# A change to a kernel

A Trainium2 kernel in raw Bass. Each change is traced through the code before it is run; then its result is given, and at the end why.

## The inputs

From the reference program:

~~~python
D_MODEL = 1024
BATCH = 1
SEQ = 256
DEPTH = 1
DEC_BATCH = 1
DEC_SEQ = 512
PAST_LEN = 128
GRID_W = 64
D_MIX = D_MODEL
D_ATTN = D_MIX // 2
D_CONV = D_MIX - D_ATTN
HEAD_DIM = 64
N_HEADS = D_ATTN // HEAD_DIM
NA_ROWS_MAX = 8
NA_COLS = 16
CONV_WIDTH = 31
N_GROUPS = 4
EXPERTS_PER_GROUP = 8
N_EXPERTS = N_GROUPS * EXPERTS_PER_GROUP
TOP_K = 2
D_EXPERT = D_MODEL // 2
MOE_BLOCK = 128
EPS = 1e-6
D_IN = 3 * D_ATTN + 2 * D_CONV
kernel_name = 'hymba_natten_conformer_hmoe_encoder'
_drawn_inputs = setup_inputs
def setup_inputs(seed: int = 0) -> dict:
    key = jax.random.key(seed)
    ks = jax.random.split(key, 24)
    f32 = jnp.float32
    nrm = lambda k, s, sc: jax.random.normal(k, s, f32) * sc
    return {
        'x_prompt': nrm(ks[0], (BATCH, SEQ, D_MODEL), 1.0),
        'x_sample': nrm(ks[1], (DEC_BATCH, DEC_SEQ, D_MODEL), 1.0),
        'norm1_g': 1.0 + nrm(ks[2], (DEPTH, D_MODEL), 0.02),
        'w_in': nrm(ks[3], (DEPTH, D_MODEL, D_IN), D_MODEL ** -0.5),
        'rpb': nrm(ks[4], (DEPTH, N_HEADS, 2 * NA_ROWS_MAX - 1, 2 * NA_COLS - 1), 0.1),
        'attn_out_g': 1.0 + nrm(ks[5], (DEPTH, D_ATTN), 0.02),
        'conv_w': nrm(ks[6], (DEPTH, CONV_WIDTH, D_CONV), CONV_WIDTH ** -0.5),
        'conv_b': nrm(ks[7], (DEPTH, D_CONV), 0.02),
        'conv_ln_g': 1.0 + nrm(ks[8], (DEPTH, D_CONV), 0.02),
        'conv_ln_b': nrm(ks[9], (DEPTH, D_CONV), 0.02),
        'conv_out_g': 1.0 + nrm(ks[10], (DEPTH, D_CONV), 0.02),
        'w_out': nrm(ks[11], (DEPTH, D_MIX, D_MODEL), D_MIX ** -0.5),
        'norm2_g': 1.0 + nrm(ks[12], (DEPTH, D_MODEL), 0.02),
        'w_group': nrm(ks[13], (DEPTH, D_MODEL, N_GROUPS), D_MODEL ** -0.5),
        'b_group': nrm(ks[14], (DEPTH, N_GROUPS), 0.01),
        'w_expert': nrm(ks[15], (DEPTH, N_GROUPS, D_MODEL, EXPERTS_PER_GROUP), D_MODEL ** -0.5),
        'b_expert': nrm(ks[16], (DEPTH, N_GROUPS, EXPERTS_PER_GROUP), 0.01),
        'w_e_gate': nrm(ks[17], (DEPTH, N_EXPERTS, D_MODEL, D_EXPERT), D_MODEL ** -0.5),
        'w_e_up': nrm(ks[18], (DEPTH, N_EXPERTS, D_MODEL, D_EXPERT), D_MODEL ** -0.5),
        'w_e_down': nrm(ks[19], (DEPTH, N_EXPERTS, D_EXPERT, D_MODEL), D_EXPERT ** -0.5),
        'final_g': 1.0 + nrm(ks[20], (D_MODEL,), 0.02),
    }
def setup_inputs(seed=0):
    import zlib
    import numpy as np
    out = dict(_drawn_inputs(seed))
    spreads = {}
    factors = {'conv_ln_g': 2.76,
     'conv_out_g': 2.671,
     'b_group': 15.766,
     'b_expert': 15.764,
     'final_g': 8.711,
     'attn_out_g': 4.898,
     'conv_ln_b': 5.516,
     'norm2_g': 3.916}
    for name, (base, spread) in spreads.items():
        noise = np.random.default_rng([zlib.crc32(name.encode()), seed]).standard_normal(out[name].shape)
        drawn = base * np.exp(spread * noise) if base else spread * noise
        out[name] = __import__('jax').numpy.asarray(drawn.astype(out[name].dtype))
    for name, factor in factors.items():
        out[name] = (out[name] * factor).astype(out[name].dtype)
    return out
~~~

## The kernel

This version passes the check below. Parts that the changes do not touch are left out, as marked.

~~~python
from contextlib import ExitStack
import numpy as np
import concourse.bass as bass
from concourse import mybir
ALU = mybir.AluOpType
ACT = mybir.ActivationFunctionType
F32 = mybir.dt.float32
F32R = mybir.dt.float32r
I32 = mybir.dt.int32
U32 = mybir.dt.uint32
AX = mybir.AxisListType
P = 128
D = 1024
KD = D // P
GRID = 64
LS, LP = 512, 256
T = LS + LP
NT = T // P
NTS = LS // P
RS, RP = LS // GRID, LP // GRID
H, DH = 8, 64
DA = H * DH
JC = (D - DA) // P
TAPS = 31
HALO = TAPS // 2
# ... lines 26 to 31 left out
BLK = 64
MAXB = 2 * T // BLK + E
NR = G + E
MAXN = T // BLK
SLOTS8 = NT + 2
MAXPAIRS = (MAXB - 7) // 2
PLACES = [((0, 3, 1), E - 3, 1), ((8, 27, 3), 6, -1), ((9, 25, 3), 12, -1), ((7, 26, 3), 19, -1), ((3, 7, 1), 20, 1), ((27, 32, 1), 24, 1)]
AT_ONCE = 3
NB = MAXB + 2
# ... lines 41 to 54 left out
V_LG, V_LB, V_GO = V_CB + JC, V_CB + 2 * JC, V_CB + 3 * JC
# ... lines 56 to 58 left out
PAIRS = H // 2
ASLOTS = PAIRS * NT
EARLY_RUNS = tuple(2 * CHUNKS.index(("v", 1)) + sub for sub in range(2))
ZERO_FROM, ZERO_TILES = 4, 2 * NT
OUT_COLS = 512
OUT_CHUNKS = 2 * D // OUT_COLS
OUT = [(n, t) for n in range(OUT_CHUNKS - 2) for t in range(NT)]
OUT += [(n, t) for ts in ((0, 1), (2,), (3,), (4,), (5,)) for n in range(OUT_CHUNKS - 2, OUT_CHUNKS) for t in ts]
# ... lines 67 to 73 stand in the diff
    if kind == "conv":
        return 3 * DA + P * i + (0 if sub else D - DA)
    if kind == "qk":
        return P * i + DA * sub
    return 2 * DA + 2 * P * i + P * sub
HI_LO = [(0, 0), (0, 1), (1, 0)]
def groups_of(c):
    return NT if CHUNKS[c][0] == "v" else 4
def parts_of(c, g):
    return 4 if CHUNKS[c][0] != "v" and g % 2 == 0 else 2
COST = dict(part=1.42, narrow=1.47, ht=0.9, sc=0.65, tn=0.45, va=0.6, inv=1.42, mean=1.28, var=1.45, rows=1.5, ssc=1.45, asum=1.45,
            po=2.85, tnh=1.7, lgt=0.9,
            lo=1.24, tap=1.04, first=0.7, last=1.75, bias=1.5, sh=1.05, rinv=0.2, norm=1.05, alo=1.03, wlo=2.3, xc=0.97, rstd=0.2,
# ... lines 87 to 102 left out
    work, before = {}, {}
    def add(name, after, cost=None):
        work[name] = (COST[name[0]] if cost is None else cost, {d for d in after if d is not None})
    def in_line(name, after, cost=None, line=None):
        key = line or name[0]
        add(name, list(after) + [before.get(key)], cost)
        before[key] = name
# ... lines 110 to 195 left out
        after = [("wlo", n)]
# ... lines 197 to 224 left out
    for name, (_, after) in work.items():
# ... lines 226 to 229 left out
        engine, at = ENGINE[name[0]], 5.0 if name[0] == "strip" else 0.0
# ... lines 231 to 238 left out
        now, engine = min((max(free[e], min(waiting.values())), e) for e, waiting in ready.items() if waiting)
# ... lines 240 to 255 left out
    at, n = {}, 0
# ... lines 257 to 282 left out
def encoder(nc, x_prompt, x_sample, norm1, w_in, rpb, vectors, w_out, norm2, router_w, router_b,
# ... lines 284 to 294 left out
    with ExitStack() as ctx:
# ... lines 296 to 311 left out
        x = sb("x", [P, NT, D])[:]
# ... lines 313 to 319 left out
        ring = sb("ring", [P, 2, (2 * KD * F + KF * D)])[:]
        slot0, slot1 = ring[:, 0, :], ring[:, 1, :]
        MID = 2 * ZW + 2 * CW + JC * T + 4 * NV * 256
# ... lines 323 to 325 left out
        big = sb("big", [P, MID + NT * DA + 3 * D])
        mid, attn, scr = big[:, 0:MID], big[:, MID:MID + NT * DA], big[:, MID + NT * DA:]
# ... lines 328 to 336 left out
        n1 = mid[:, o + 2 * NV * 256:o + 2 * NV * 256 + D]
        attn_sq = mid[:, o:o + 3 * T].rearrange("p (b n) -> p b n", b=3)
        h2 = mid[:, 0:NT * D].rearrange("p (t d) -> p t d", t=NT)
        x2T = mid[:, NT * D:NT * D + 2 * D].rearrange("p (b k n) -> p b k n", b=2, k=KD)
        slot2_gu, slot2_dn = big[:, (NT + 2) * D:(NT + 2) * D + 2 * KD * F], big[:, 0:KF * D]
# ... lines 342 to 344 left out
        up_w = [g[:, KD * F:].rearrange("p (k f) -> p k f", k=KD) for g in gus]
        down_w = [d.rearrange("p (k d) -> p k d", k=KF) for d in dns]
        taken_at = [(slot2_gu if t < 4 else slot2_dn)[:, 2 * (t % 4) * D:2 * (t % 4 + 1) * D].rearrange("p (j d) -> p j d", j=2)
                    for t in range(NT)]
        FH = F // 2
        o = KF * D
        HD = D // 2
        xb2 = [big[:, o + HD * q:o + HD * (q + 1)] for q in range(2)]
# ... lines 353 to 358 stand in the diff
        junk = scr[:, 2 * D:3 * D]
        neg_s = scr[:, 0:512].rearrange("p (e n) -> p e n", e=2)
        prob = scr[:, 512:1536].rearrange("p (b e n) -> p b e n", b=2, e=2)
        probT = scr[:, 1536:2048].rearrange("p (e n) -> p e n", e=2)
        sig = scr[:, 2048:2048 + T]
        n2 = sb("n2", [P, D])
        fin_g = n2[:]
        spare = sb("spare", [P, D])
# ... lines 367 to 371 left out
        ident = sb("ident", [P, P])
# ... lines 373 to 394 left out
        o = NT * D
# ... lines 396 to 401 left out
        before = after(SLOTS8 * E)
# ... lines 403 to 405 left out
        both = spare[:, 2 * NT * BLK:2 * NT * BLK + SLOTS8 * E]
# ... lines 407 to 419 left out
        late_hot = junk[:, 0:T].rearrange("p (t n) -> p t n", t=NT)
        row_tokens = sb("row_tokens", [P, NB]); late_token = sb("late_token", [P, 1]); late_over = sb("late_over", [P, 1])
# ... lines 422 to 429 left out
        gate_of = [sb(f"gate_of{q}", [P, 1]) for q in range(2)]
        even = sb("even", [1, MAXPAIRS]); cnt2 = sb("cnt2", [1, 2])
        table = sb("table", [1, 4 * E + 2], I32)
        ps = ctx.enter_context(nc.psum_tensor("ps", [P, 8, 512], F32))
# ... lines 434 to 472 left out
        xt_ps, xt_ready, y_done, y_evac = sem("xt_ps"), sem("xt_ready"), sem("y_done"), sem("y_evac")
        xb_in, y_out = ([sem(f"{what}{q}") for q in range(2)] for what in ("xb_in", "y_out"))
        to_copied, gates_hot, gates_ps, gate_copied = (
            sem("to_copied"), sem("gates_hot"), sem("gates_ps"), sem("gate_copied"))
# ... lines 477 to 481 left out
        stored_added, xf_done = sem("stored_added"), sem("xf_done")
        tokens_out, late_copied, late_ready, late_y, late_done = (
            sem("tokens_out"), sem("late_copied"), sem("late_ready"), sem("late_y"), sem("late_done"))
# ... lines 485 to 496 left out
        def logits(pe, t):
# ... lines 498 to 500 left out
            for k in range(KD):
                mm = pe.matmul(ps[:, 6, t * NR:(t + 1) * NR], x2T[:, t % 2, k, :], wr[:, k, :],
                               start=(k == 0), stop=(k == KD - 1))
            mm.then_inc(lg_done, 1)
        @block.sync
        def _(sp):
# ... lines 507 to 512 left out
            for t in range(NT):
                sp.dma_start(x[:, t, :], rows_of(x_prompt, x_sample, t)).then_inc(x_in[t], 16)
                if t == 0:
                    sp.dma_start(n1, bass.AP(norm1.tensor, 0, [[0, P], [1, D]])).then_inc(n1_in, 16)
# ... lines 517 to 523 left out
            sp.dma_start(n2_column[:], bass.AP(norm2.tensor, 0, [[1, P], [P, KD]]), allow_slow_non_contiguous=True).then_inc(small_in, 16)
            sp.dma_start(br[:], bass.AP(router_b.tensor, 0, [[0, P], [1, NR]])).then_inc(small_in, 16)
            sp.dma_start(n2[:], bass.AP(norm2.tensor, 0, [[0, P], [1, D]])).then_inc(norms_in, 16)
# ... lines 527 to 542 left out
            def load_w_out(n):
                part, cols = n // 2, slice(n % 2 * OUT_COLS, (n % 2 + 1) * OUT_COLS)
# ... lines 545 to 568 left out
            def load(e, landed, to, w, ks):
                if w is w_down:
                    src = w[0, bass.ds(e, 1), ks.start * P:ks.stop * P, :].rearrange("e (p k) d -> p (e k) d", p=P)
                else:
                    src = w[0, bass.ds(e, 1)].rearrange("e (p k) f -> p (e k) f", p=P)[:, ks, :]
# ... lines 574 to 577 left out
            def load_expert(i, s):
                place = SLOTS * i + s
                e = sp.value_load(table[0:1, bass.ds(place + (3 * E + 2), 1)], min_val=0, max_val=E - 1)
                end = sp.value_load(table[0:1, bass.ds(place + (2 * E - SLOTS), 1)], min_val=1, max_val=MAXB)
# ... lines 582 to 585 left out
                sp.wait_ge(y_done, end)
# ... lines 587 to 607 left out
            sp.dma_start(fin_g, bass.AP(final_g.tensor, 0, [[0, P], [1, D]])).then_inc(norms_in, 16)
            sp.wait_ge(h2_out, 32 * NT)
            sp.wait_ge(x2t_done, NT)
            load_some(2, 2, 4, 6)
            sp.wait_ge(table_ready, 1)
            with sp.Fori(1, E // SLOTS) as i:
                for s in range(SLOTS):
                    load_expert(i, s)
            for place in range(E // SLOTS * SLOTS, E):
                load_expert(place // SLOTS, place % SLOTS)
# ... lines 618 to 624 stand in the diff
            for t in range(NT):
                sp.wait_ge(fin_done, t + 1)
                sp.dma_start(rows_of(y_prompt, y_sample, t), x[:, t, :]).then_inc(out_done, 16)
            sp.wait_ge(out_done, 16 * NT)
        @block.gpsimd
        def _(pool):
            n_link = [0]
# ... lines 632 to 635 left out
            link(nc.gpsimd.memset(ident[:], 0.0))
            link(nc.gpsimd.memset(tri[:], 0.0))
            nc.gpsimd.memset(half_neg[:], -0.5).then_inc(consts, 1)
            nc.gpsimd.affine_select(out=ident[:], in_=ident[:], compare_op=ALU.not_equal, fill=1.0, base=0,
# ... lines 640 to 647 left out
            link(nc.gpsimd.iota(thr[:], [[BLK, MAXN]], base=0, channel_multiplier=0, allow_small_or_imprecise_dtypes=True))
# ... lines 649 to 655 left out
            nc.gpsimd.iota(block_row[:], [[BLK, NB]], base=0, channel_multiplier=0,
# ... lines 657 to 663 left out
            nc.gpsimd.iota(key_first[:, 0:AT_ONCE], [[-BLK * MAXB, AT_ONCE]], base=-BLK * MAXB, channel_multiplier=0,
# ... lines 665 to 669 left out
            def root(out, in_, scale, ready, n):
# ... lines 671 to 708 left out
            def load_rows(b, q):
                nc.gpsimd.tensor_copy(idx_of[q][:], idx[:, bass.ds(b, 1)]).then_inc(idx_copied, 1)
# ... lines 711 to 718 left out
            def gate_column(b, q):
                nc.gpsimd.tensor_copy(gate_of[q][:], row_gates[:, bass.ds(b, 1)]).then_inc(gate_copied, 1)
            def store_rows(b, q):
                pool.wait_ge(y_evac, b + 2)
                pool.sem_inc(pool_passed, 1)
                nc.gpsimd.tensor_copy(to_of[q][:], idx[:, bass.ds(b, 1)]).then_inc(to_copied, 1)
                pool.wait_ge(to_copied, b + 1)
                pool.sem_inc(pool_passed, 1)
                pool.indirect_dma_start(
                    out=results, out_offset=bass.IndirectOffsetOnAxis(ap=to_of[q][:], axis=0), in_=yb2[q], in_offset=None,
                    bounds_check=4 * T - 1, oob_is_err=False).then_inc(y_out[q], 16)
# ... lines 730 to 735 left out
            pairs = pool.value_load(table[0:1, 3 * E:3 * E + 1], min_val=(E - 7) // 2, max_val=MAXPAIRS)
            rest = pool.value_load(table[0:1, 3 * E + 1:3 * E + 2], min_val=2, max_val=3)
            pool.wait_ge(idx_ready, 3)
            pool.wait_ge(y_evac, 1)
# ... lines 740 to 744 left out
            with pool.Fori(0, pairs) as i:
                for q in range(2):
                    store_rows(2 * i + q, q)
# ... lines 748 to 750 left out
            store_rows(2 * pairs, 0)
            gate_column(2 * pairs + 2, 0)
            pool.wait_ge(xb_copied, 2 * pairs + 3)
            load_rows(2 * pairs + 4, 0)
            store_rows(2 * pairs + 1, 1)
            gate_column(2 * pairs + 3, 1)
            pool.wait_ge(xb_copied, 2 * pairs + 5)
            load_rows(2 * pairs + 5, 0)
            store_rows(2 * pairs + 2, 0)
            gate_column(2 * pairs + 4, 0)
            store_rows(2 * pairs + 3, 1)
            with pool.Fori(1, rest) as j:
                pool.wait_ge(xb_copied, 2 * pairs + j + 5)
                load_rows(2 * pairs + j + 5, 0)
                store_rows(2 * pairs + j + 3, 0)
                gate_column(2 * pairs + j + 4, 0)
            gate_column(2 * pairs + rest + 4, 1)
# ... lines 768 to 781 stand in the diff
        @block.tensor
        def _(pe):
            pe.wait_ge(consts, CONSTS)
            def turn_h(t):
                pe.wait_ge(xs_ready, t + 1)
                if t >= 3:
                    pe.wait_ge(h_ready, t - 2)
                for k in range(KD):
                    mm = pe.transpose(ps[:, 2 + 2 * (t % 3) + k // 4, (k % 4) * P:(k % 4 + 1) * P],
                                      xs[:, t % 2, k * P:(k + 1) * P], ident[:])
                mm.then_inc(xps, 1)
            for t in range(4):
                turn_h(t)
            def win(c, g, q):
# ... lines 796 to 804 left out
                for k in range(q * KD // parts, (q + 1) * KD // parts):
                    for m, (hi_w, hi_h) in enumerate(HI_LO):
                        flags = dict(start=(k == 0 and m == 0), stop=(k == KD - 1 and m == 2))
                        if kind == "v":
                            mm = pe.matmul(ps[:, n % 2, 0:2 * P], hT[:, k // 4, hi_h, k % 4, g * P:(g + 1) * P],
                                           split_of(2 * c)[:, :, hi_w, k, :], **flags)
                        else:
                            sub, cols, size = columns(g)
                            mm = pe.matmul(ps[:, n % 2, 0:size], w_split[:, sub, hi_w, k, :], hT[:, k // 4, hi_h, k % 4, cols], **flags)
                if q == parts - 1:
                    mm.then_inc(win_done, 1)
            def scores(k):
# ... lines 817 to 821 left out
                for e in range(2):
                    half = slice(e * DH, (e + 1) * DH)
                    if t < NTS:
                        at = KEY_COLUMNS_AT[t]
                        keys = kT[half, j, 0:LS].rearrange("p (r c) -> p r c", c=GRID)[:, :, at:at + 256 // RS]
# ... lines 827 to 830 left out
            def turn(k):
# ... lines 832 to 834 left out
                for e in range(2):
                    for c in range(2):
                        mm = pe.transpose(ps[:, 4, (2 * e + c) * P:(2 * e + c + 1) * P], prob[:, k % 2, e, c * P:(c + 1) * P],
                                          ident[:])
                mm.then_inc(pt_done, 1)
            def columns_of(t):
                return 6 + t // 4, slice(t % 4 * P, (t % 4 + 1) * P)
            def values(k):
                j, t = divmod(k, NT)
                bank, cols = columns_of(t)
# ... lines 845 to 851 left out
                for c in range(2):
                    for e in range(2):
                        mm = pe.matmul(ps[e * DH:(e + 1) * DH, bank, cols],
                                       vals[:, VALUES_AT[t][c], (2 * j + e) * DH:(2 * j + e + 1) * DH],
                                       probT[:, e, c * P:(c + 1) * P], start=(c == 0), stop=(c == 1))
                mm.then_inc(o_done, 1)
            def inverse_sums(j):
                pe.wait_ge(rinv_ready, j + 1)
                pe.wait_ge(vout_done, 2 * j + 2)
                for t in range(NT):
                    bank, cols = (5, slice(t * P, (t + 1) * P)) if t < 4 else (7, slice((t - 2) * P, (t - 1) * P))
                    for e in range(2):
                        mm = pe.matmul(ps[e * DH:(e + 1) * DH, bank, cols], rinv[:, j % 2, e, t:t + 1].to_broadcast([P, DH]),
                                       ident[:], start=True, stop=True)
                mm.then_inc(inverse_done, 1)
            def by_token(bank, squares):
                for t in range(NT):
                    mm = pe.matmul(ps[:, bank, t:t + 1], squares[:, t * P:(t + 1) * P], ones[:, 0:1], start=True, stop=True)
# ... lines 870 to 887 left out
            def over_rows():
                pe.wait_ge(rootl, 1)
                for t in range(NT):
                    mm = pe.matmul(ps[:, t // 4, t % 4 * P:(t % 4 + 1) * P], rl[:, t:t + 1].to_broadcast([P, P]), ident[:],
                                   start=True, stop=True)
                mm.then_inc(rows_done, 1)
# ... lines 894 to 897 left out
            def out(g):
# ... lines 899 to 909 left out
                for k in range(JC):
                    for m, (hi_w, hi_m) in enumerate(HI_LO):
                        mm = pe.matmul(ps[:, OUT_BANK[g], :], mT[:, part, hi_m, k, t * P:(t + 1) * P],
                                       wo_split[n % 2][:, hi_w, k, :],
                                       start=(k == 0 and m == 0), stop=(k == JC - 1 and m == 2))
                mm.then_inc(wout_done, 1)
            def turn_x2(t):
# ... lines 917 to 921 left out
                bank = 4 * (1 - t % 2)
                for k in range(KD):
                    mm = pe.transpose(ps[:, bank + k // 4, (k % 4) * P:(k % 4 + 1) * P],
                                      x[:, t, k * P:(k + 1) * P], ident[:])
                mm.then_inc(x2t_done, 1)
# ... lines 927 to 975 left out
            pe.matmul(ps[:, 1, E:2 * E], column[:, 2:3].to_broadcast([E, P]), ident[0:E, 0:E], start=True, stop=True).then_inc(order_ps, 1)
            pe.matmul(ps[:, 3, E:2 * E], token[0:E, 0:1].to_broadcast([E, P]), at_place, start=True, stop=True).then_inc(order_ps, 1)
            stay_busy(14)
            for a in range(2 * NT):
                if a % NT == 0:
                    pe.wait_ge(onehot_ready, a // NT + 1)
                for half in range(2):
                    mm = pe.matmul(ps[half * BLK:(half + 1) * BLK, 5, 0:NB], row_hot[:, a, :], block_hot[:, a, :],
                                   start=(a == 0), stop=(a == 2 * NT - 1))
            mm.then_inc(idx_ps, 1)
            stay_busy(6)
            pe.wait_ge(gates_hot, 1)
            for a in range(2 * NT):
                for half in range(2):
                    mm = pe.matmul(ps[half * BLK:(half + 1) * BLK, 2, 0:NB], row_hot[:, a, :], block_hot[:, a, :],
                                   start=(a == 0), stop=(a == 2 * NT - 1))
            mm.then_inc(gates_ps, 1)
            stay_busy(4)
            def turn_rows():
                for k in range(KD // 2):
                    mm = pe.transpose(ps[:, 4, k * P:(k + 1) * P], xb[:, k * P:(k + 1) * P], ident[:])
                mm.then_inc(xt_ps, 1)
            def gate_up(s, target, q, h):
                fs = slice(h * FH, (h + 1) * FH)
                for k in range(q * KD // 2, (q + 1) * KD // 2):
# ... lines 1001 to 1005 left out
                    mm = pe.matmul(ps[BLK:2 * BLK, 6 * h + 1, 0:FH], xT[:, k % (KD // 2), q, :], up_w[s][:, k, fs],
                                   start=(k == 0), stop=(k == KD - 1))
                if q:
                    mm.then_inc(gu_done[h], 1)
                elif h:
                    mm.then_inc(gu_half, 1)
            def turn_hidden(b, h):
                pe.wait_ge(hb_ready[h], b + 1)
                pe.sem_inc(pe_passed, 1)
                for k in range(KF // 2):
                    mm = pe.transpose(ps[:, 5 * (1 - h), k * BLK:(k + 1) * BLK],
                                      hb[:, h * FH + k:(h + 1) * FH:2], ident[0:BLK, 0:BLK])
                mm.then_inc(ht_ps[h], 1)
            def expert_block(b, s, target):
                pe.wait_ge(xt_ready, b + 1)
                for q in range(2):
                    for h in range(2):
                        gate_up(s, target, q, h)
                turn_hidden(b, 0)
                pe.wait_ge(xb_copied, b + 2)
                pe.sem_inc(pe_passed, 1)
                turn_rows()
                turn_hidden(b, 1)
                pe.wait_ge(y_evac, b + 1)
                for k in range(KF):
                    if k % (KF // 2) == 0:
                        pe.wait_ge(ht_ready[k // (KF // 2)], b + 1)
                        pe.wait_ge(dn_in[s][k // (KF // 2)], target)
                    pe.matmul(ps[0:BLK, 2, :], hbT[:, k, :], down_w[s][:, k, 0:512], start=(k == 0), stop=(k == KF - 1))
                    mm = pe.matmul(ps[BLK:2 * BLK, 2, :], hbT[:, k, :], down_w[s][:, k, 512:1024],
                                   start=(k == 0), stop=(k == KF - 1))
                mm.then_inc(y_done, 1)
# ... lines 1038 to 1041 left out
            def expert(place, s, target):
                n = pe.value_load(table[0:1, bass.ds(place, 1)], min_val=1, max_val=MAXN)
                first = pe.value_load(table[0:1, bass.ds(place + E, 1)], min_val=0, max_val=MAXB - 1)
                with pe.Fori(0, n) as j:
                    expert_block(first + j, s, target)
            with pe.Fori(0, E // SLOTS) as i:
                for s in range(SLOTS):
                    expert(SLOTS * i + s, s, 16 * i + 16)
# ... lines 1050 to 1070 stand in the diff
        def _(act):
            def hi_of_run(run):
                act.wait_ge(win_in[run % 2], 16 * (run // 2 + 1))
                if run in EARLY_RUNS:
                    act.wait_ge(win_done, 1)
                elif run >= 2:
                    act.wait_ge(win_done, run_freed(run_before(run)))
                nc.scalar.activation(split_of(run)[:, run % 2, 0], w_raw[:, run % 2], ACT.Copy).then_inc(hi_done, 1)
            def hi_of_h(t):
                act.wait_ge(xps, t + 1)
                src = ps[:, 2 + 2 * (t % 3):4 + 2 * (t % 3), :].rearrange("p a (k n) -> p a k n", n=P)
                nc.scalar.activation(hT[:, :, 0, :, t * P:(t + 1) * P], src, ACT.Copy).then_inc(hhi_done, 1)
# ... lines 1083 to 1095 left out
            def write_strip(n):
# ... lines 1097 to 1099 left out
                src = bass.AP(rpb.tensor, (h * RPBROWS + first_row) * RPBW + RPBW // 2 + k0 - q0,
# ... lines 1101 to 1104 left out
            def take_out(c, g):
# ... lines 1106 to 1108 left out
                if kind == "conv":
                    _, cols, size = columns(g)
                    if g == 0 and i:
                        act.wait_ge(z_done, 2 * i)
                    nc.scalar.activation(sig[:, cols], ps[:, n % 2, 0:size], ACT.Sigmoid).then_inc(sig_ready, 1)
                elif kind == "qk":
                    sub, cols, size = columns(g)
                    if sub:
                        nc.scalar.activation(kT[:, i, cols].rearrange("p (r c) -> p c r", c=GRID),
                                             ps[:, n % 2, 0:size].rearrange("p (c r) -> p c r", c=GRID),
                                             ACT.Copy).then_inc(copy_done, 1)
                    else:
                        nc.scalar.activation(qT[:, i, cols], ps[:, n % 2, 0:size], ACT.Copy,
                                             scale=DH ** -0.5).then_inc(copy_done, 1)
                else:
# ... lines 1124 to 1130 left out
                    nc.scalar.activation(dst, src, ACT.Copy).then_inc(copy_done, 1)
# ... lines 1132 to 1142 left out
            def turned(k):
# ... lines 1144 to 1146 left out
                nc.scalar.activation(probT.rearrange("p e n -> p (e n)"), ps[:, 4, :], ACT.Copy).then_inc(ptc_done, 1)
            def values_out(j):
                for bank, cols in ((6, slice(0, 4 * P)), (7, slice(4 * P, T))):
                    act.wait_ge(o_done, NT * (j + 1))
                    nc.scalar.activation(attn[:, j, cols], ps[:, bank, 0:cols.stop - cols.start], ACT.Copy).then_inc(vout_done, 1)
            def hi_of_attention(j):
# ... lines 1153 to 1155 left out
                nc.scalar.activation(mT[:, 0, 0, j, :], attn[:, j, :], ACT.Copy,
                                     scale=vec[:, V_GO + j:V_GO + j + 1]).then_inc(ahi_done, 1)
# ... lines 1158 to 1170 left out
            def hi_of_conv(j):
                act.wait_ge(silu_done, j + 1)
                nc.scalar.activation(mT[:, 1, 0, j, :], conv_out[:, j, :], ACT.Copy,
                                     scale=vec[:, V_GO + JC + j:V_GO + JC + j + 1]).then_inc(chi_done, 1)
# ... lines 1175 to 1179 left out
            def hi_of_w_out(n):
# ... lines 1181 to 1185 left out
                nc.scalar.activation(wo_split[n % 2][:, 0], wo_raw[n % 2], ACT.Copy).then_inc(ohi_done, 1)
# ... lines 1187 to 1191 left out
            def turned_x2(t):
# ... lines 1193 to 1195 left out
                bank = 4 * (1 - t % 2)
                nc.scalar.activation(x2T[:, t % 2, :, :].rearrange("p k n -> p (k n)"),
                                     ps[:, bank:bank + 2, :].rearrange("p a b -> p (a b)"),
                                     ACT.Copy).then_inc(x2t_ready, 1)
# ... lines 1200 to 1232 left out
            act.wait_ge(dd_ready, 1)
            nc.scalar.activation(ex[:], dd[:], ACT.Exp).then_inc(ex_ready, 1)
            nc.scalar.activation(silu_first[:], half_neg[:, 0:1], ACT.Silu)
            act.wait_ge(gates_ps, 1)
            nc.scalar.activation(row_gates[:], ps[:, 2, 0:NB], ACT.Copy).then_inc(y_evac, 1)
            act.wait_ge(idx_ps, 1)
            nc.scalar.activation(row_tokens[:], ps[:, 5, 0:NB], ACT.Copy).then_inc(tokens_out, 1)
# ... lines 1240 to 1246 stand in the diff
                act.wait_ge(ht_ps[0], b + 1)
                nc.scalar.activation(hbT[:, 0:KF // 2, :].rearrange("p k n -> p (k n)"), ps[:, 5, 0:KF // 2 * BLK],
                                     ACT.Copy).then_inc(ht_ready[0], 1)
# ... lines 1250 to 1260 stand in the diff
                for q in range(2):
                    expert_block(2 * i + (q + 2), q, i + 1)
            for q in range(2):
# ... lines 1264 to 1271 stand in the diff
                    act.wait_ge(sqf, t)
                nc.scalar.activation(taken_at[t][:, 1, :], x[:, t, :], ACT.Square, accum_out=ssf[:, t:t + 1]).then_inc(sqf, 1)
        @block.vector
        def _(dve):
            n_link = [0]
            def link(ins):
                n_link[0] += 1
# ... lines 1279 to 1283 left out
            def scaled(t):
# ... lines 1285 to 1287 left out
                nc.vector.scalar_tensor_tensor(xs[:, t % 2, :], x[:, t, :], r1[:, t:t + 1], n1,
                                               ALU.mult, ALU.mult).then_inc(xs_ready, 1)
            def lo_of_h(t):
                dve.wait_ge(hhi_done, t + 1)
                src = ps[:, 2 + 2 * (t % 3):4 + 2 * (t % 3), :].rearrange("p a (k n) -> p a k n", n=P)
                cols = slice(t * P, (t + 1) * P)
                nc.vector.tensor_tensor(hT[:, :, 1, :, cols], src, fp32(hT[:, :, 0, :, cols]), ALU.subtract).then_inc(h_ready, 1)
# ... lines 1295 to 1307 left out
            def glu(c, g):
# ... lines 1309 to 1312 left out
                at, R, n, cols = (HALO + LS + HALO, RP, LP, slice(LS, T)) if g % 2 else (HALO, RS, LS, slice(0, LS))
                nc.vector.tensor_tensor(zpad[:, i % 2, at:at + n].rearrange("p (r c) -> p c r", c=GRID),
                                        ps[:, g % 2, 0:n].rearrange("p (c r) -> p c r", r=R),
                                        sig[:, cols].rearrange("p (c r) -> p c r", r=R), ALU.mult).then_inc(z_done, 1)
# ... lines 1317 to 1358 left out
            def heads_out(j):
                dve.wait_ge(inverse_done, j + 1)
                for bank, inv, cols in ((5, slice(0, 4 * P), slice(0, 4 * P)), (7, slice(2 * P, 4 * P), slice(4 * P, T))):
                    nc.vector.tensor_tensor(attn[:, j, cols], attn[:, j, cols], ps[:, bank, inv], ALU.mult).then_inc(attn_done, 1)
            def lo_of_attention(j):
                dve.wait_ge(ahi_done, j + 1)
                nc.vector.scalar_tensor_tensor(mT[:, 0, 1, j, :], attn[:, j, :], vec[:, V_GO + j:V_GO + j + 1],
                                               fp32(mT[:, 0, 0, j, :]), ALU.mult, ALU.subtract).then_inc(a_done, 1)
# ... lines 1367 to 1370 left out
            def centred(j):
                dve.wait_ge(mean_done, JC)
                total = ps[:, 0:2, :].rearrange("p a b -> p (a b)")[:, 0:T]
                nc.vector.scalar_tensor_tensor(conv_out[:, j, :], total, -1.0 / DA, conv_out[:, j, :],
                                               ALU.mult, ALU.add).then_inc(xc_done, 1)
# ... lines 1376 to 1380 left out
            def normed(j):
# ... lines 1382 to 1384 left out
                nc.vector.tensor_tensor(conv_out[:, j, :], conv_out[:, j, :], rstd, ALU.mult).then_inc(zn_done, 1)
            def lo_of_conv(j):
                dve.wait_ge(chi_done, j + 1)
                nc.vector.scalar_tensor_tensor(mT[:, 1, 1, j, :], conv_out[:, j, :],
                                               vec[:, V_GO + JC + j:V_GO + JC + j + 1], fp32(mT[:, 1, 0, j, :]),
                                               ALU.mult, ALU.subtract).then_inc(c_done, 1)
            def with_product(g):
                n, t = OUT[g]
                r, cols = (rc if n // 2 else ra), slice(n % 2 * OUT_COLS, (n % 2 + 1) * OUT_COLS)
# ... lines 1394 to 1402 left out
                nc.vector.scalar_tensor_tensor(x[:, t, cols], ps[:, OUT_BANK[g], :], r[:, t:t + 1], x[:, t, cols],
                                               ALU.mult, ALU.add).then_inc(x2_done, 1)
            def second_norm(t):
# ... lines 1406 to 1410 left out
                nc.vector.scalar_tensor_tensor(h2[:, t, :].rearrange("n (k p) -> n p k", k=KD),
                                               x[:, t, :].rearrange("n (p k) -> n p k", k=KD), r2[:, t:t + 1],
                                               n2[:].rearrange("n (p k) -> n p k", k=KD), ALU.mult, ALU.mult).then_inc(h2_ready, 1)
# ... lines 1414 to 1475 left out
            V.tensor_tensor(el, lg[:, :, G:].rearrange("p t (g e) -> p t g e", g=G), in_group, ALU.mult).then_inc(gd_ready, 1)
# ... lines 1477 to 1485 left out
            V.tensor_tensor_scan(before, again[:], both, 0.0, ALU.mult, ALU.add).then_inc(order_ready, 1)
# ... lines 1487 to 1493 left out
            own = ident[0:E, 0:E]
# ... lines 1495 to 1509 left out
            V.tensor_tensor_scan(from_place, onesr[0:E], at_place, 0.0, ALU.mult, ALU.add).then_inc(order_ready, 1)
# ... lines 1511 to 1527 left out
            for j in range(2):
# ... lines 1529 to 1533 left out
                V.tensor_tensor(block_hot[:, some], block_hot[:, some], token[:, some].unsqueeze(2).to_broadcast([P, NT, NB]),
                                ALU.mult).then_inc(onehot_ready, 1)
# ... lines 1536 to 1545 left out
            V.scalar_tensor_tensor(block_hot, block_hot, 0.0, gates[:].rearrange("p j t -> p (j t)").unsqueeze(2).to_broadcast(
                [P, 2 * NT, NB]), ALU.is_gt, ALU.mult).then_inc(gates_hot, 1)
            link(V.tensor_scalar(even[:], even[:], ends[0:1, E:], None, ALU.is_lt))
            link(V.tensor_reduce(cnt2[:, 0:1], even[:], AX.X, ALU.add))
            link(V.scalar_tensor_tensor(cnt2[:, 1:2], cnt2[:, 0:1], -2.0, ends[0:1, E:], ALU.mult, ALU.add))
# ... lines 1551 to 1554 left out
            pairs = dve.value_load(table[0:1, 3 * E:3 * E + 1], min_val=(E - 7) // 2, max_val=MAXPAIRS)
            rest = dve.value_load(table[0:1, 3 * E + 1:3 * E + 2], min_val=2, max_val=3)
# ... lines 1557 to 1563 left out
            def hidden(b):
                for h in range(2):
                    fs = slice(h * FH, (h + 1) * FH)
                    dve.wait_ge(sg_ready[h], b + 1)
                    nc.vector.tensor_tensor(hb[:, fs], ps[BLK:2 * BLK, 6 * h + 1, 0:FH], sG[:, fs],
                                            ALU.mult).then_inc(hb_ready[h], 1)
            def expert_block(b, next_q, landed):
                hidden(b)
                rows_in(b + 1)
                copy_rows(b + 2, next_q, landed)
            def with_stored(t, j):
# ... lines 1575 to 1577 left out
                nc.vector.tensor_tensor(x[:, t, :], x[:, t, :], taken_at[t][:, j, :], ALU.add).then_inc(stored_added, 1)
# ... lines 1579 to 1583 left out
            for q in range(2):
                expert_block(q, q, 2)
            with dve.Fori(0, pairs) as i:
                for q in range(2):
                    expert_block(2 * i + (q + 2), q, i + 3)
            for q in range(2):
                expert_block(2 * pairs + (q + 2), 0, pairs + (q + 3))
            with dve.Fori(1, rest) as j:
# ... lines 1592 to 1613 stand in the diff
                dve.wait_ge(rootf, t + 1)
                nc.vector.scalar_tensor_tensor(x[:, t, :], x[:, t, :], rf[:, t:t + 1], fin_g,
                                               ALU.mult, ALU.mult).then_inc(fin_done, 1)
            dve.wait_ge(norms_in, 32)
            for t in range(NT):
                for tile, j in LATER:
                    if tile == t:
                        with_stored(tile, j)
# ... lines 1622 to 1626 left out
def kernel(x_prompt, x_sample, norm1_g, w_in, rpb, attn_out_g, conv_w, conv_b, conv_ln_g, conv_ln_b, conv_out_g,
# ... lines 1628 to 1635 left out
    router = np.concatenate([np.asarray(w_group)[0], np.asarray(w_expert)[0].transpose(1, 0, 2).reshape(D, E)], axis=1)
# ... lines 1637 to 1656 left out
~~~

## The check

Each version is built for the chip and then run in the instruction-level simulator with its race detector on. The run must end, and the outputs must be finite and agree with the reference within bounds. A version can fail by a data race, a semaphore race, a deadlock, NaN or inf, wrong values, a read of memory that it has not written, or a refusal by the build. The simulator fills memory that was never written with NaN and refuses most reads of bytes that still belong to an earlier tile. The race detector takes semaphore waits and drains, with what follows from them, as order. Queue order serves between TensorE's matmuls and transposes, except in the row-tile case below; on another engine it does not order a compute instruction's write after an earlier compute instruction's read, whatever the distance. It also counts as data races, when nothing orders them, two engines on one PSUM bank and 32-partition quadrant, reads included; two matmuls from different row tiles of one tiling mode into one bank and quadrant; and two Pool instructions in which different Q7 cores both read or both write the same 16 partitions, the cores being counted from each operand's start partition. A wait on an engine's compute instruction covers its earlier compute instructions. Most reads of SBUF or PSUM bytes last written under another tensor's name are refused, padding included.

## Change 1, to the kernel above

~~~diff
--- before.py
+++ after.py
@@ -67,7 +67,8 @@
 HALF = NT * OUT_CHUNKS // 2
 OUT_BANK = [(2, 3, 5, 6, 7)[s % 5] if s < HALF else (7, 2, 3)[s % 3] for s in range(len(OUT))]
 OUT_BEFORE = [max((b for b in range(s) if OUT_BANK[b] == OUT_BANK[s]), default=None) for s in range(len(OUT))]
-SOON, LATER = [(0, 0)], [(0, 1), (1, 0), (1, 1), (2, 0), (2, 1), (3, 0), (4, 0)]
+SOON, LATER = [(0, 0), (0, 1), (1, 0)], [(2, 0), (3, 0), (4, 0), (5, 0)]
+LATE_BANK = (0, 6, 2, 4, 0, 6)
 BY_VECTOR = SOON + LATER
 def run_column(run):
     (kind, i), sub = CHUNKS[run // 2], run % 2
@@ -353,6 +354,7 @@
         xT = big[:, o + D:o + D + KD * BLK].rearrange("p (k s n) -> p k s n", k=KD // 2, s=2)
         sG = big[64:128, o + D + KD * BLK:o + D + KD * BLK + F]
         hb = big[0:BLK, o + D + KD * BLK:o + D + KD * BLK + F]
+        y_both = big[:, o + 2 * D:o + 3 * D]
         yb2 = [big[:, o + 2 * D + HD * q:o + 2 * D + HD * (q + 1)] for q in range(2)]
         hbT = big[:, o + 3 * D:o + 3 * D + KF * BLK].rearrange("p (k n) -> p k n", k=KF)
         xs = scr[:, 0:2 * D].rearrange("p (b d) -> p b d", b=2)
@@ -618,7 +620,7 @@
             pairs = sp.value_load(table[0:1, 3 * E:3 * E + 1], min_val=(E - 7) // 2, max_val=MAXPAIRS)
             rest = sp.value_load(table[0:1, 3 * E + 1:3 * E + 2], min_val=2, max_val=3)
             sp.wait_ge(y_out[1], 16 * (pairs + 2))
-            sp.wait_ge(y_out[0], 16 * (pairs + rest + 2))
+            sp.wait_ge(y_out[0], 16 * (pairs + rest + 1))
             for t in range(NT):
                 for j in range(2):
                     sp.dma_start(taken_at[t][:, j, :], results_whole[j * T + t * P:j * T + (t + 1) * P, :]).then_inc(taken_in[t], 16)
@@ -768,14 +770,16 @@
             pool.wait_ge(tokens_out, 1)
             pool.wait_ge(xb_in[0], 16 * (pairs + rest) + 48)
             pool.sem_inc(pool_passed, 1)
-            nc.gpsimd.tensor_copy(late_token[:], row_tokens[:, bass.ds(2 * pairs + rest + 4, 1)]).then_inc(late_copied, 1)
-            store_rows(2 * pairs + rest + 3, 0)
             pool.wait_ge(gate_copied, 2 * pairs + rest + 5)
             pool.sem_inc(pool_passed, 1)
+            for q in range(2):
+                half = slice(q * BLK, (q + 1) * BLK)
+                nc.gpsimd.tensor_copy(late_token[half], row_tokens[half, bass.ds(2 * pairs + rest + (q + 3), 1)]
+                                      ).then_inc(late_copied, 1)
+                pool.wait_ge(late_copied, q + 1)
             pool.wait_ge(y_out[1], 16 * (pairs + 2))
-            pool.wait_ge(y_out[0], 16 * (pairs + rest + 2))
+            pool.wait_ge(y_out[0], 16 * (pairs + rest + 1))
             pool.sem_inc(pool_passed, 1)
-            pool.wait_ge(late_copied, 1)
             for t in range(NT):
                 pool.wait_ge(sqf, t + 1)
                 root(rf[:, t:t + 1], ssf[:, t:t + 1], 1.0 / D, rootf, 1)
@@ -1050,21 +1054,20 @@
             for place in range(E // SLOTS * SLOTS, E):
                 expert(place, place % SLOTS, 16 * (place // SLOTS + 1))
             pe.wait_ge(late_ready, 1)
-            pe.wait_ge(late_y, 1)
+            pe.wait_ge(late_y, 2)
             for t in range(NT):
-                if t >= 2:
-                    pe.wait_ge(xf_done, t - 1)
+                if t >= 4:
+                    pe.wait_ge(xf_done, t - 3)
                 stored = [j for j in range(2) if (t, j) not in BY_VECTOR]
                 for half in range(2):
-                    own = slice(half * BLK, (half + 1) * BLK)
-                    mm = pe.matmul(ps[:, 6 * (t % 2) + half, :], late_hot[own, t, :], yb2[1][own, :],
+                    mm = pe.matmul(ps[:, LATE_BANK[t] + half, :], late_hot[:, t, :], y_both[:, half * 512:(half + 1) * 512],
                                    start=True, stop=(not stored))
                 if stored:
                     pe.wait_ge(taken_in[t], 32)
                 for j in stored:
                     for half in range(2):
                         cols = slice(half * 512, (half + 1) * 512)
-                        mm = pe.matmul(ps[:, 6 * (t % 2) + half, :], ident[:], taken_at[t][:, j, cols],
+                        mm = pe.matmul(ps[:, LATE_BANK[t] + half, :], ident[:], taken_at[t][:, j, cols],
                                        start=False, stop=(j == stored[-1]))
                 mm.then_inc(late_done, 1)
         @block.scalar
@@ -1240,7 +1243,7 @@
             act.wait_ge(table_ready, 1)
             pairs = act.value_load(table[0:1, 3 * E:3 * E + 1], min_val=(E - 7) // 2, max_val=MAXPAIRS)
             rest = act.value_load(table[0:1, 3 * E + 1:3 * E + 2], min_val=2, max_val=3)
-            def expert_block(b, q, stored, evacuated=y_evac):
+            def hidden_block(b):
                 for h in range(2):
                     act.wait_ge(gu_done[h], b + 1)
                     nc.scalar.activation(sG[:, h * FH:(h + 1) * FH], ps[0:BLK, 6 * h, 0:FH], ACT.Silu).then_inc(sg_ready[h], 1)
@@ -1250,11 +1253,17 @@
                 act.wait_ge(ht_ps[1], b + 1)
                 nc.scalar.activation(hbT[:, KF // 2:, :].rearrange("p k n -> p (k n)"), ps[:, 0, 0:KF // 2 * BLK],
                                      ACT.Copy).then_inc(ht_ready[1], 1)
+            def expert_block(b, q, stored):
+                hidden_block(b)
                 act.wait_ge(y_done, b + 1)
                 act.wait_ge(gate_copied, b + 1)
                 if stored is not None:
                     act.wait_ge(y_out[q], 16 * stored)
-                nc.scalar.activation(yb2[q], ps[:, 2, :], ACT.Copy, scale=gate_of[q][:]).then_inc(evacuated, 1)
+                nc.scalar.activation(yb2[q], ps[:, 2, :], ACT.Copy, scale=gate_of[q][:]).then_inc(y_evac, 1)
+            def kept(q, half):
+                own = slice(half * BLK, (half + 1) * BLK)
+                return nc.scalar.activation(y_both[q * BLK:(q + 1) * BLK, half * 512:(half + 1) * 512], ps[own, 2, :], ACT.Copy,
+                                            scale=gate_of[q][own])
             for q in range(2):
                 expert_block(q, q, None)
             with act.Fori(0, pairs) as i:
@@ -1264,8 +1273,17 @@
                 expert_block(2 * pairs + (q + 2), q, pairs + 1)
             with act.Fori(1, rest) as j:
                 expert_block(2 * pairs + j + 3, 0, pairs + j + 1)
-            expert_block(2 * pairs + rest + 3, 0, pairs + rest + 1)
-            expert_block(2 * pairs + rest + 4, 1, pairs + 2, late_y)
+            hidden_block(2 * pairs + rest + 3)
+            act.wait_ge(y_done, 2 * pairs + rest + 4)
+            act.wait_ge(gate_copied, 2 * pairs + rest + 4)
+            act.wait_ge(y_out[0], 16 * (pairs + rest + 1))
+            act.wait_ge(y_out[1], 16 * (pairs + 2))
+            kept(0, 0)
+            kept(0, 1).then_inc(y_evac, 1)
+            hidden_block(2 * pairs + rest + 4)
+            act.wait_ge(y_done, 2 * pairs + rest + 5)
+            act.wait_ge(gate_copied, 2 * pairs + rest + 5)
+            kept(1, 0).then_inc(late_y, 1)
             for t in range(NT):
                 act.wait_ge(xf_done, t + 1)
                 if t >= 1:
@@ -1592,22 +1610,26 @@
                 expert_block(2 * pairs + j + 3, 0, pairs + j + 4)
             last = 2 * pairs + rest + 4
             expert_block(2 * pairs + rest + 3, 0, pairs + rest + 3)
-            dve.wait_ge(late_copied, 1)
+            dve.wait_ge(late_copied, 2)
             link(V.tensor_scalar(late_over[:], late_token[:], float(2 * T), float(-2 * T), ALU.is_gt, ALU.mult))
             link(V.tensor_tensor(late_token[:], late_token[:], late_over[:], ALU.add))
             link(V.tensor_scalar(late_token[:], late_token[:], 0.5, 0.5, ALU.mult, ALU.add))
             link(V.tensor_tensor(late_at[:], late_token[:].to_broadcast([P, NT]), tile_at[:], ALU.subtract))
             V.tensor_tensor(late_hot, lane[:].unsqueeze(1).to_broadcast([P, NT, P]),
                             late_at[:].unsqueeze(2).to_broadcast([P, NT, P]), ALU.is_equal).then_inc(late_ready, 1)
-            hidden(last)
             for t, j in SOON:
                 with_stored(t, j)
+            hidden(last)
+            dve.wait_ge(y_done, last + 1)
+            dve.wait_ge(gate_copied, last + 1)
+            nc.vector.tensor_scalar(y_both[BLK:2 * BLK, 512:1024], ps[BLK:2 * BLK, 2, :], gate_of[1][BLK:2 * BLK], None,
+                                    ALU.mult).then_inc(late_y, 1)
             def with_late(t):
                 dve.wait_ge(late_done, t + 1)
                 added = [n for n, (tile, _) in enumerate(BY_VECTOR) if tile == t]
                 if added:
                     dve.wait_ge(stored_added, added[-1] + 1)
-                bank = 6 * (t % 2)
+                bank = LATE_BANK[t]
                 nc.vector.tensor_tensor(x[:, t, :], x[:, t, :], ps[:, bank:bank + 2, :].rearrange("p a b -> p (a b)"),
                                         ALU.add).then_inc(xf_done, 1)
             def last_norm(t):
~~~

### Trace

1. The diff, in order.
 - `SOON`, `LATER`: new lists of (tile, j). `LATE_BANK = (0, 6, 2, 4, 0, 6)` is added.
 - `y_both`: a view of `big` over both `yb2` halves.
 - SP: the final `y_out[0]` wait drops to `16 * (pairs + rest + 1)`.
 - Pool: the last `store_rows` goes; `late_token` is copied in two halves with `late_copied` 1 and 2.
 - PE: `late_y` 2, 128-row matmuls over `y_both`, banks from `LATE_BANK`, `xf_done` wait from t = 4.
 - ACT: `hidden_block`, `kept`; the last two blocks land in `y_both`.
 - DVE: `late_copied` 2, `SOON` before `hidden(last)`, a `tensor_scalar` out of bank 2, `LATE_BANK` in `with_late`.

2. Store counts. Write p = pairs, r = rest, last = 2p+r+4. Slot 0 stores: p in the loop, then blocks 2p and 2p+2, then `2 * pairs + j + 3` for j = 1..r-1. That makes p+2+(r-1) = p+r+1. Slot 1: p, then 2p+1 and 2p+3, making p+2. With r = 2 the final slot 0 store is block 2p+4 = last-2. The new SP, Pool and ACT thresholds equal these totals, so every store has ended when they pass.

3. `y_evac`. It gets 1 from `row_gates`, one per block 0..last-2 (last-1 blocks), and one from `kept(0, 1)`: last+1 in all. PE's block `last` waits `y_evac >= last + 1`, which is met only by `kept(0, 1)`. That increment also covers `kept(0, 0)`, earlier on ACT, so bank 2 is not overwritten while being read. Nothing printed waits for more.

4. Does ACT overwrite `yb2` bytes still being stored? `y_both` is columns o+2D..o+3D, exactly `yb2[0]` (first 512) and `yb2[1]` (next 512). Before `kept(0, 0)` ACT waits on both `y_out` totals. DVE writes partitions 64:128, columns 512:1024, with no `y_out` wait of its own. It waits `y_done >= last + 1`; PE reached that after `y_evac >= last + 1`, incremented by an instruction after ACT's `y_out` waits. The chain closes it.

5. Is all of `y_both` written before PE reads it? `kept(0,0)`: rows 0:64, columns 0:512. `kept(0,1)`: rows 0:64, columns 512:1024, from PSUM partitions 64:128. `kept(1,0)`: rows 64:128, columns 0:512, from PSUM 0:64. DVE: rows 64:128, columns 512:1024. The four quarters tile it. `late_y` receives one increment from ACT and one from DVE; a wait for 2 out of a total of 2 needs both. ACT's covers its earlier `kept` writes.

6. Operands. The passing `sG` already moves PSUM 0:64 to SBUF 64:128 on ScalarE. The pointer scale `gate_of[q][own]` starts where the input does. DVE takes one PSUM input and an SBUF scalar, and writes fp32 to SBUF. Each is a permitted access for its engine.

7. Bank 2 with two readers: ACT reads partitions 0:64 in `kept(1, 0)` while DVE reads 64:128. The Trainium skill's PSUM page states that collisions are per bank and 32-partition quadrant; quadrants 0,1 and 2,3 are disjoint.

8. Gates. `gate_column(2p+j+4, 0)` at j = r-1 serves block last-1; `gate_column(last, 1)` serves the last. ACT waits `gate_copied` last and last+1, DVE last+1. Both `gate_of` columns keep their final values from there.

9. Pool halves. Each copy has equal input and output start partitions, writes disjoint rows, and is followed by `pool.wait_ge(late_copied, q + 1)`. Columns are last-1 for rows 0:64 and last for rows 64:128, matching the rows of `y_both`. Before them Pool waits `gate_copied` 2p+r+5, its own already issued increments, so it does not stall. DVE waits for 2 before altering `late_token`. `late_hot` then holds 128 row tokens, and K = 128 sums both blocks, even if one token appears in both.

10. Block last-1 is no longer stored, so its `results` rows must be zero when read back. The passing code already leaves block `last` unstored and reads all 2T rows, with `ZERO_TILES = 2 * NT`, the whole of them. The zeroing instructions are in left-out lines; the printed constant covers 2T rows.

11. Does SP now load `taken_at` into slot 2 too early? Slot 2 last serves place 29. Places 30 and 31 have at least one block each (`min_val=1`), so place 29 ends by block last-2. That block's `y_out` follows its `y_evac`, which follows its `y_done`, after every PE read of slot 2. `slot2_gu` is 8D..16D and `slot2_dn` 0..4D; the live `xT`, `hb`, `y_both` and `hbT` are within 4D..8D. No overlap.

12. Cycle check for `SOON` before `hidden(last)`. The additions need `taken_in[0]` and `[1]`, hence stores through last-2, hence DVE's `hidden` up to last-2, already done. SP's last weight loads wait on `y_done` of earlier places. Nothing there needs block `last`, so no cycle forms.

13. PE late loop. t = 0: banks 0,1, no stored operand, `stop=True`. t = 1: 6,7 plus (1,1). t = 2: 2,3. t = 3: 4,5. t = 4: 0,1 again after `xf_done >= 1`; t = 5: 6,7 after 2. Readers before the first use: ACT reads banks 0, 5, 6 and 2 before its `late_y`; DVE reads 1, 7, 4 and 2 before its own. PE's closing `turn_rows` in bank 4 is earlier PE work. Bank 3's router readers are long past on DVE. All closed by `late_y` 2 and the `xf_done` waits.

14. Coverage of the stored sums: DVE takes (0,0), (0,1), (1,0), (2,0), (3,0), (4,0), (5,0); PE takes (1,1) and (2..5, 1). All 12 occur once. `with_late` thresholds are 2, 3, 4, 5, 6, 7, matching `BY_VECTOR` order. ACT's `Square` output overwrites `taken_at[t][:, 1, :]` only after `xf_done`, which follows PE's read (`late_done`) or DVE's additions.

15. Could (0,0) and (0,1), now adjacent in `SOON`, race on `x[:, 0, :]`? The helper's waits are in left-out lines 1575 to 1577. The old `LATER` ran (1,0), (1,1) back to back through the same helper in its printed loop, so it has to order such a pair; whether its condition is keyed by list position is not visible.

16. Weighing: no printed line leaves an access open. The riskiest new access is DVE's write into `y_both[64:128, 512:1024]`, closed by `pe.wait_ge(y_evac, b + 1)` behind ACT's `y_out` waits. The remaining doubt is the unseen wait inside `with_stored`. The forecast is a pass.

Verdict before the run: it passes the check (chance of passing: 82 in 100).

### Result

The version failed with a data race.

~~~text
RaceCondition: Serialization hazard (Pool instruction with Q7 core 4 reading SBUF partitions 64-79 then Pool instruction with Q7 core 0 reading SBUF partitions 64-79): the earlier instruction completes at semaphore $218 >= 304 and engine Pool has only waited for $218 >= 288 when the current instruction issues; two Q7 cores both reading, or both writing, the same 16 SBUF partitions at the same time can corrupt data and hang the Pool engine (seen on trn2 hardware). Make the Pool engine wait for the earlier instruction's completion before it issues the current one.
Earlier instruction:
I-913 :  PL DMACopy out=[dt.float32@results_set:[[512, 3072], [1, 512]]] in=[dt.float32@big_set+6144:[[17528, 128], [1, 512]], dt.uint32@to_of0_set:[[1, 128], [1, 1]], R[Pool_val_3071_911]] queue=qPoolDynamic mode=Copy oob_is_err=False cce_op=AluOpType.bypass single_packet=False ant_dge_precooked=False  update:S[y_out0]+=16
Current instruction:
I-951 :  PL TensorCopy out=[dt.float32@late_token_set+64:[[1, 64], [1, 1]]] in=[dt.float32@row_tokens_set:R[Pool_tmp_956][[58, 64], [1, 1]]]  update:S[late_copied]++1
~~~

## Trying a fix

The message names I-913, the indirect store of `store_rows` that reads offsets from `to_of0`, and I-951, the second `late_token` copy. The store spans 128 partitions, so its core 4 reads 64-79. The copy starts at partition 64, so its core 0 reads 64-79. Semaphore $218 is `y_out0`: the store ends it at 304, while Pool knows only 288. The change split the copy into halves and placed it before `pool.wait_ge(y_out[0], 16 * (pairs + rest + 1))`; the old full-height copy gave each core its usual partitions. Step 9 checked operand starts and `late_copied`, not outstanding stores. A repair can complete both store slots before the copy from partition 64. Moving the two existing `y_out` waits ahead of the loop supplies that without new counts. No other printed Pool compute instruction starts at partition 64.

~~~diff
--- before.py
+++ after.py
@@ -773,4 +773,7 @@
             pool.wait_ge(gate_copied, 2 * pairs + rest + 5)
             pool.sem_inc(pool_passed, 1)
+            pool.wait_ge(y_out[1], 16 * (pairs + 2))
+            pool.wait_ge(y_out[0], 16 * (pairs + rest + 1))
+            pool.sem_inc(pool_passed, 1)
             for q in range(2):
                 half = slice(q * BLK, (q + 1) * BLK)
@@ -778,7 +781,4 @@
                                       ).then_inc(late_copied, 1)
                 pool.wait_ge(late_copied, q + 1)
-            pool.wait_ge(y_out[1], 16 * (pairs + 2))
-            pool.wait_ge(y_out[0], 16 * (pairs + rest + 1))
-            pool.sem_inc(pool_passed, 1)
             for t in range(NT):
                 pool.wait_ge(sqf, t + 1)
~~~

Both totals count every store issued, so I-913 has reached 304 before the shifted copy starts. The stores end at block `2 * pairs + rest + 2`, which needs nothing after DVE's `late_copied` wait, so no cycle forms. All increments stay equal in number. Remaining risks are the unseen waits of `with_stored` and slot 1 row loads, whose completion Pool likely learns through `xb_copied`. They leave some doubt, but a pass is likelier. Chance of passing: 80 in 100.

The patched version passed the check.

The run confirms that waiting for both store slots before the copies removes the reported hazard, and that no deadlock or second fault stood behind it in the simulator; the patched version was not run on a chip. The patch cures the fault. It gives up the overlap of the two `late_token` copies, and of DVE's `late_hot` work behind them, with the last stores. No other printed place needs mending.

## Why change 1 failed

The stated check and the message give the rule: cores are counted from each operand's start partition, and Pool must wait for the earlier instruction's completion before it issues one in which a different core also reads, or also writes, the same 16 partitions. The `gate_copied` and `late_copied` waits concern copies and say nothing of a DMA's completion.

Before the change, `late_token[:]` started at partition 0, so each partition kept its core.

A chip could be harmed: the message reports corruption and hangs on trn2 hardware.

The trace in hindsight. Step 9 went wrong. It cleared the copies because "Each copy has equal input and output start partitions, writes disjoint rows", and checked only their mutual order and the `gate_copied` wait. It never assigned Q7 cores from `half = slice(q * BLK, (q + 1) * BLK)` at q = 1, nor compared them with Pool instructions still in flight.

The diff itself shows the `y_out` waits standing below the copies; the patched version has them above. Step 2 had computed the final total pairs+rest+1, but used it only for the later SP, Pool and ACT waits, not for what Pool had waited for when the copies issue. Step 16's choice of the DVE write as the riskiest access passed over the Pool copy that starts at partition 64. Its claim that "no printed line leaves an access open" was false: the printed Pool lines put no wait for the last indirect DMA before that copy.

To carry over. When a full-height Pool instruction is split into copies that start at another partition, map its Q7 cores from the new start and check that Pool has waited for the completion of earlier Pool instructions, indirect DMAs included, wherever a different core in each instruction reads, or in each writes, the same 16 partitions.
